# A change to a kernel

A Trainium2 kernel in raw Bass. Each change is traced through the code before it is run; then its result is given, and at the end why.

## The inputs

From the reference program:

~~~python
D_MODEL = 2048
BATCH = 1
SEQ = 256
DEPTH = 1
ATTN_WIDTH = D_MODEL // 2
SSM_WIDTH = D_MODEL - ATTN_WIDTH
HEAD_DIM = 128
N_HEADS = ATTN_WIDTH // HEAD_DIM
ROT_DIM = HEAD_DIM // 4
ROPE_THETA = 500000.0
DILATED_PATTERNS = ((128, 1), (512, 4), (2048, 16))
ATT_BLOCK = 128
SSM_GROUP = 16
N_SSM_GROUPS = SSM_WIDTH // SSM_GROUP
SSM_STATE = 64
DT_MIN = 1e-3
DT_MAX = 1e-1
D_FF = -(-8 * D_MODEL // (3 * 256)) * 256
IN_WIDTH = 3 * ATTN_WIDTH + SSM_WIDTH
RMS_EPS = 1e-6
N_MEM = 256
LRU_WIDTH = D_MODEL
LRU_BLOCKS = 16
LRU_BLOCK_DIM = LRU_WIDTH // LRU_BLOCKS
CONV_WIDTH = 4
LRU_C = 8.0
N_Q_HEADS = 16
N_KV_HEADS = 4
Q_GROUP = N_Q_HEADS // N_KV_HEADS
WINDOW = 128
BLOCK = 128
N_X_HEADS = 4
X_HEAD_DIM = D_MODEL // N_X_HEADS
D_FF_2 = 4 * D_MODEL
N_BRANCH = 3
ROPE_THETA_2 = 10000.0
EPS = 1e-6
SPLITS = (LRU_WIDTH, LRU_WIDTH, N_Q_HEADS * HEAD_DIM, N_KV_HEADS * HEAD_DIM,
          N_KV_HEADS * HEAD_DIM, N_X_HEADS * X_HEAD_DIM, N_BRANCH * D_MODEL)
def setup_inputs(seed=0):
    out = dict(first_inputs(seed))
    for name, value in second_inputs(seed + 1).items():
        if name != "x":
            out[name + "_2"] = value
    return out
def setup_inputs(seed=0):
    import zlib
    import numpy as np
    out = dict(_drawn_inputs(seed))
    spreads = {}
    factors = {'norm1_g': 5.095,
     'a_re': 200.0,
     'log_dt': 2.679,
     'b_re': 12.067,
     'b_im': 12.04,
     'c_re': 11.556,
     'c_im': 12.088,
     'b_glu': 8.0,
     'norm2_g': 2.972,
     'norm_mem_2': 6.925,
     'br_f_2': 200.0,
     'bi_f_2': 190.862,
     'br_b_2': 200.0,
     'bi_b_2': 193.295,
     'attn_sink_2': 176.576,
     'conv_b_2': 8.0,
     'wr_f_2': 4.773,
     'wi_f_2': 2.736,
     'wr_b_2': 4.746,
     'wi_b_2': 2.699,
     'a_im': 3.06,
     'w_br_attn_2': 3.225}
    for name, (base, spread) in spreads.items():
        noise = np.random.default_rng([zlib.crc32(name.encode()), seed]).standard_normal(out[name].shape)
        drawn = base * np.exp(spread * noise) if base else spread * noise
        out[name] = __import__('jax').numpy.asarray(drawn.astype(out[name].dtype))
    for name, factor in factors.items():
        out[name] = (out[name] * factor).astype(out[name].dtype)
    return out
~~~

## The kernel

This version passes the check below. Parts that the changes do not touch are left out, as marked.

~~~python
import math
from contextlib import ExitStack
import numpy as np
import concourse.bass as bass
from concourse import mybir
D = 2048
T = 256
P = 128
KT = D // P
AW = 1024
HD = 128
H1 = AW // HD
# ... lines 13 to 35 left out
class At:
    def __init__(self, reg, k, c):
        self.reg, self.k, self.c = reg, k, c
    def __call__(self, mul=1, add=0):
        c = mul * self.c + add
        if self.reg is None:
# ... lines 42 to 52 left out
def wait(eng, sem, value):
    if not isinstance(value, int) or value > 0:
        eng.wait_ge(sem, value)
def ix(value, n=1):
    return slice(value, value + n) if isinstance(value, int) else bass.ds(value, n)
class Gemm:
    bodies_before = evacs_before = 0
    def __init__(self, w, bodies, unroll=1, blocks=1):
        self.w, self.bodies, self.unroll, self.blocks = w, bodies, unroll, blocks
        self.kt = w.shape[3] // GC
        self.first, self.evacs = Gemm.bodies_before, Gemm.evacs_before
# ... lines 64 to 78 left out
def program(nc, A, out):
# ... lines 80 to 94 left out
    lru_in, lru_gate = Gemm(A["w_lru_in"], 4), Gemm(A["w_lru_gate"], 4)
    in_q2 = Gemm(A["w_in_q2"], 4)
    in_k2, in_v2 = Gemm(A["w_in_k2"], 1), Gemm(A["w_in_v2"], 1)
    in_qm = Gemm(A["w_in_qm"], 4)
# ... lines 99 to 102 left out
    stages += [lru_in, lru_gate, in_q2, in_k2, in_v2, in_qm] + branches + [out2] + [g for pair in ffn2 for g in pair]
    ctx = ExitStack()
    with ctx:
# ... lines 106 to 118 left out
        Q2 = sb("late", [P, 4096])
        WK = sb("work", [P, 4096])
# ... lines 121 to 126 left out
        rms = sb("rms", [P, 2, T])
# ... lines 128 to 137 left out
        def vec(name, a=0, n=None):
            start, size = VEC[name]
            n = size - a if n is None else n
            return vecs[:, start + a:start + a + n] if isinstance(a, int) else vecs[:, bass.ds(a + start, n)]
        def view(buf, at, shape):
            n = int(np.prod(shape))
            v = buf[:, at:at + n]
            return v if len(shape) == 1 else v.rearrange("p (a b) -> p a b", b=shape[1])
        q2, wk = Q2, WK
        fcyc, kcyc, acyc = view(q2, 0, [T]), view(q2, 256, [T]), view(q2, 512, [T])
        sin_t = [view(q2, 768 + 512 * n, [T]) for n in range(2)]
        cos_t = [view(q2, 1024 + 512 * n, [T]) for n in range(2)]
        prod_c, prod_s = view(q2, 1792, [2, T]), view(q2, 2304, [2, T])
        state_g = view(q2, 2816, [2, T])
        state_h = [view(q2, 3328, [2, T]), masks[:, 1, :].rearrange("p (a t) -> p a t", a=2)]
        state_h += [gate_rows[:, n, :].rearrange("p (a t) -> p a t", a=2) for n in range(2)]
        c_stage = view(wk, 2816, [2, P])
        qk_rot, rot_tmp = view(wk, 0, [2, T]), view(wk, 512, [2, T])
        probs, probs_t = view(wk, 1024, [2, T]), view(wk, 1536, [2, T])
        v_stage = view(wk, 2048, [2, P])
        mem_raw = [view(wk, 0, [4, T]), view(wk, 1024, [4, T]), ZP[:, 24:28, :], ZP[:, 28:32, :]]
        b_raw = [view(q2, 0, [PAIRS, 32]), view(q2, 1024, [PAIRS, 32])]
        b_bar = [view(q2, 2048, [PAIRS, 32]), view(q2, 3072, [PAIRS, 32])]
        h_rows = H[:, :, :].rearrange("p a t -> p (a t)").rearrange("p (n d) -> p n d", n=2)
        hg_rows = Q2[:, :].rearrange("p (n d) -> p n d", n=2)
        final_row = ZP[:, KT:KT + UT, :].rearrange("p a t -> p (a t)")
        y_rows = ZP[:, 0:KT, :].rearrange("p a t -> p (a t)").rearrange("p (n d) -> p n d", n=2)
        yg_rows = ZP[:, KT:2 * KT, :].rearrange("p a t -> p (a t)").rearrange("p (n d) -> p n d", n=2)
        post_rows = [view(wk, 0, [D]), view(wk, D, [D])]
# ... lines 167 to 172 stand in the diff
        merged = ZP[:, KT:2 * KT, :].rearrange("p a t -> p (a t)").rearrange("p (n d) -> p n d", n=2)
        q_late = Q2[:, :].rearrange("p (a t) -> p a t", t=T)
        lru_xc = [view(wk, 1792 * n, [T]) for n in range(2)]
        lru_a = [view(wk, 1792 * n + 256, [2, T]) for n in range(2)]
        lru_w = [view(wk, 1792 * n + 768, [2, T]) for n in range(2)]
        lru_i = [view(wk, 1792 * n + 1280, [2, T]) for n in range(2)]
        lru_tmp = [view(wk, 3584, [2, T]), acc[:, :, :]]
        lru_weights = [masks[:, n, :].rearrange("p (m n) -> p m n", m=4) for n in range(2)]
        pos_raw, ang, ang_tmp = wk[:, 0:T], wk[:, 256:512], wk[:, 512:768]
        k2, v2 = view(wk, 0, [4, T]), view(wk, 1024, [2, 4 * P])
        q_rot, scores2 = view(wk, 2048, [T]), view(wk, 2304, [2, T])
        probs2_t, v2_stage = view(wk, 2816, [2, T]), view(wk, 3328, [2, P])
        probs2 = view(wk, 3584, [2, T])
        qm_stage, mk, mv = view(wk, 0, [4, T]), view(wk, 1024, [4, T]), view(wk, 2048, [4, GC])
        m_probs, m_probs_t = view(wk, 3072, [2, T]), view(wk, 3584, [2, T])
        values = ZP[:, 3 * UT:4 * UT, :].rearrange("p a t -> p (a t)").rearrange("p (k c) -> p k c", k=2)
        by_head = ZP[:, :, :].rearrange("p (a b) t -> p b a t", b=H1)
        def heads(h, first, n):
            v = by_head[:, ix(h()), first:first + n, :]
            return v.rearrange("p b a t -> p (b a) t") if n > 1 else v.rearrange("p b a t -> p (b a t)")
        def v_head(h):
            return values[:, :, ix(h(HD), HD)]
# ... lines 195 to 205 left out
        evac = [sem(f"evac{n}") for n in range(2)]
# ... lines 207 to 215 left out
        hi_done, lo_done, mm_done = sem("hi_done"), sem("lo_done"), sem("mm_done")
# ... lines 217 to 233 left out
        u_done, scans_done, dirs_summed, lru_y = sem("u_done"), sem("scans_done"), sem("dirs_summed"), sem("lru_y")
# ... lines 235 to 243 left out
        half_done, scaled, silu_scaled = sem("half_done"), sem("scaled"), sem("silu_scaled")
# ... lines 245 to 252 left out
        def parts_loaded(eng, q, i):
            wait(eng, bu_done, q(4, i - 1))
            step = in_scratch[ix(q()), 32 * i:32 * i + 32]
# ... lines 256 to 260 left out
        def _(sp):
            sp.dma_start(vecs[:, :], A["vecs"]).then_inc(vecs_in, 16)
            first_tile = {in_qk: 0, in_v: 2, mem_k: 3, mem_v: 5}
            def next_parts(g, b, j):
                q, half = b.halved().plus(first_tile[g]), b.c % 2
                if j == 2 and g is in_qk and b() == 0:
# ... lines 267 to 269 left out
                elif j == 1 and not (g is in_qk and b() == 0):
                    parts_loaded(sp, q, 2 * half + 1)
                if j == 5:
                    parts_loaded(sp, q.plus(half), 2 - 2 * half)
            for g in stages:
                if g is mem_k:
                    sp.wait_ge(late_out, 32)
                for b, _ in g.stretches(sp, peel=g in (in_u, in_qk, out_attn)):
                    for j in range(SLOTS):
                        if g is in_u and b() == 0 and j < 4:
                            sp.dma_start(H[:, 4 * j:4 * j + 4, :], A["x"][:, 4 * j:4 * j + 4, :]).then_inc(x_in[j], 16)
                        wait(sp, lo_done, b(SLOTS, SLOTS * g.first + j - RING + 1))
                        sp.dma_start(RAW[:, j % RING:j % RING + 1, 0:g.kt * GC],
                                     g.w[ix(b(2, j // UNITS)), j % UNITS].rearrange("a p n -> p a n"))\
# ... lines 284 to 286 left out
                        if g is out_attn and j % 4 == 2 and 2 * b() + j // 4 < 3:
                            parts_loaded(sp, At(None, 0, 7), 2 * b() + j // 4 + 1)
                        if g in branches and j == 4 and b.c % 2 == 0:
                            wait(sp, evac[1], b(1, g.evacs - 1))
                            sp.dma_start(bias_row[:, :], A["gate_bias_rows"][ix(b.halved()(1, 4 * branches.index(g)))]
# ... lines 292 to 298 left out
        def _(pe):
            def first_of(b):
                return isinstance(b(), int) and b() == 0
            def rows(g, b, j, operands, squared=False, rows_before=False):
# ... lines 303 to 305 left out
                if i == 0 and first_of(block.plus(-(block.c % 2))) and not rows_before:
                    pe.wait_ge(evac[block()], g.evacs)
                elif i == 0:
                    wait(pe, evac[0], block(1, g.evacs - 1))
                    wait(pe, evac[1], block(1, g.evacs - 1))
# ... lines 311 to 326 left out
            def units(g, b, j, operands, tokens_out=False, rows_before=False):
                wait(pe, lo_done, b(SLOTS, SLOTS * g.first + j + 1))
                per = UNITS // g.blocks
                group, i = b.times(g.blocks).plus(j // (2 * per)), j % per
                p = j // per % 2
                if i == 0 and rows_before and j < UNITS:
                    pe.wait_ge(evac[0], g.evacs - 1 + p)
                    pe.wait_ge(evac[1], g.evacs - 1 + p)
                elif i == 0:
                    wait(pe, evac[p], group(1, g.evacs))
                xh, xl, off = operands
                for n in range(2):
                    for k in range(g.kt):
                        kk = off + i * g.kt + k
                        first, end = i == 0 and k == 0, i == per - 1 and k == g.kt - 1
                        o = GP[:, 2 * p + n, 0:T]
                        if tokens_out:
                            cols = slice(k * GC, (k + 1) * GC)
                            wh, wl = HI[:, j % RING, cols], LO[:, j % RING, cols]
                            ah, al = xh[:, kk, n * P:(n + 1) * P], xl[:, kk, n * P:(n + 1) * P]
                            pe.matmul(o, ah, wh, start=first, stop=False)
                            pe.matmul(o, al, wh, start=False, stop=False)
                            mm = pe.matmul(o, ah, wl, start=False, stop=end)
                        else:
                            cols = slice(k * GC + n * P, k * GC + (n + 1) * P)
                            wh, wl = HI[:, j % RING, cols], LO[:, j % RING, cols]
                            pe.matmul(o, wh, xh[:, kk, :], start=first, stop=False)
                            pe.matmul(o, wh, xl[:, kk, :], start=False, stop=False)
                            mm = pe.matmul(o, wl, xh[:, kk, :], start=False, stop=end)
                mm.then_inc(mm_done, 1)
            def unit_pairs(g, b, j, rows_before):
                p = j // UNITS
                wait(pe, lo_done, b(SLOTS, SLOTS * g.first + j + 1))
                if j % UNITS == 0 and rows_before:
                    pe.wait_ge(evac[0], g.evacs - 1 + p)
                    pe.wait_ge(evac[1], g.evacs - 1 + p)
                elif j % UNITS == 0:
                    wait(pe, evac[p], b(1, g.evacs))
                for k in range(g.kt):
                    kk = (j % UNITS) * g.kt + k
                    first, end = j % UNITS == 0 and k == 0, j % UNITS == UNITS - 1 and k == g.kt - 1
                    for n in range(2):
                        cols = slice(k * GC + n * P, k * GC + (n + 1) * P)
                        pe.matmul(GP[:, 2 * p + n, :], HI[:, j % RING, cols], XS[:, kk, :, :].rearrange("p a t -> p (a t)"),
                                  start=first, stop=False)
                    for n in range(2):
                        cols = slice(k * GC + n * P, k * GC + (n + 1) * P)
                        mm = pe.matmul(GP[:, 2 * p + n, 0:T], LO[:, j % RING, cols], XS[:, kk, 0, :], start=False, stop=end)
                mm.then_inc(mm_done, 1)
# ... lines 376 to 391 left out
            def ssm(slot, b, q0):
                q, half = b.halved().plus(q0), b.c % 2
# ... lines 394 to 425 left out
            def rows_spread(n):
                pe.wait_ge(row_diag, n + 1)
                pe.matmul(bank_a[:, 0, :], ones[:, :], rms[:, 1, :], start=True, stop=True).then_inc(row_spread, 1)
# ... lines 429 to 436 left out
            def residual_turned(c, before, source):
                if before:
                    pe.wait_ge(hg_done, c + 1)
                else:
                    pe.wait_ge(evac[0], out_ssm.evacs + c + 1)
                    pe.wait_ge(evac[1], out_ssm.evacs + c + 1)
# ... lines 443 to 454 left out
            for b, _ in in_u.stretches(pe, peel=True):
                for j in range(SLOTS):
# ... lines 457 to 463 left out
                    units(in_u, b, j, x)
            for b, _ in in_qk.stretches(pe, peel=True):
                for j in range(SLOTS):
                    ssm(j, b, 0)
                    units(in_qk, b, j, x)
# ... lines 469 to 473 left out
            for b, _ in mem_k.stretches(pe, peel=True):
                for j in range(SLOTS):
# ... lines 476 to 479 left out
                    units(mem_k, b, j, u, rows_before=first_of(b))
# ... lines 481 to 486 left out
            for b, _ in out_attn.stretches(pe, peel=True):
                for j in range(SLOTS):
# ... lines 489 to 497 left out
                    rows(out_attn, b, j, x, rows_before=True)
            ssm_out(q7)
            for b, _ in glu.stretches(pe, peel=True):
                for j in range(SLOTS):
                    if j < 2:
                        pe.wait_ge(yl_done, (1, 3)[j])
                    units(glu, b, j, (XH, XL, UT), rows_before=True)
# ... lines 505 to 512 left out
            for n, (up, down) in enumerate(ffn1):
                for b, _ in up.stretches(pe, peel=True):
                    for j in range(SLOTS):
                        if n == 0 and first_of(b):
# ... lines 517 to 522 left out
                        unit_pairs(up, b, j, rows_before=first_of(b))
# ... lines 524 to 543 left out
            for b, _ in lru_in.stretches(pe, peel=True):
                for j in range(SLOTS):
                    if first_of(b):
                        if j == 1:
                            residual_turned(3, 4, hg_rows)
                        if j < 4:
# ... lines 550 to 556 stand in the diff
                    lru(j, b, 0)
                    units(lru_gate, b, j, x)
            for b, _ in in_q2.stretches(pe, peel=False):
                for j in range(SLOTS):
                    lru(j, b, 4)
                    units(in_q2, b, j, x)
# ... lines 563 to 572 stand in the diff
                    if slot == 4 * n + 2:
                        wait(pe, rope_done, h(1, H1 + 1))
                        wait(pe, masked, h(1, H1))
                        kv = k2[:, ix(b.halved()()), :].rearrange("p a t -> p (a t)")
                        for t in range(2):
# ... lines 578 to 599 left out
            def memory(slot, b):
                h, half = b.halved(), b.c % 2
                if slot == 6 and half == 0:
# ... lines 603 to 609 left out
                if slot == 3 and half == 1:
# ... lines 611 to 616 left out
                if slot == 5 and half == 1:
# ... lines 618 to 634 left out
            for n, g in enumerate(branches):
                for b, _ in g.stretches(pe, peel=True):
                    for j in range(SLOTS):
# ... lines 638 to 649 left out
                        rows(g, b, j, u if b.c % 2 else x, rows_before=n > 0)
            for b, _ in out2.stretches(pe, peel=True):
                for j in range(SLOTS):
# ... lines 653 to 656 left out
                    rows(out2, b, j, x, squared=True, rows_before=True)
# ... lines 658 to 667 left out
            for n, (up, down) in enumerate(ffn2):
                for b, _ in up.stretches(pe, peel=True):
                    for j in range(SLOTS):
                        if n == 0 and first_of(b):
                            if j == 0:
                                pe.wait_ge(y_sq, 8)
                                pe.wait_ge(evac[1], up.evacs)
# ... lines 675 to 680 left out
                            if j == 7:
                                pe.wait_ge(z_diag, 1)
                                pe.wait_ge(pre_lo, 4)
                                pe.matmul(bank_a[:, 0, :], ones[:, :], rms[:, 1, :], start=True, stop=True).then_inc(z_row, 1)
                        unit_pairs(up, b, j, rows_before=first_of(b))
# ... lines 686 to 699 left out
        def stream(eng, g, split, late, events, tail=None):
            for b, _ in g.stretches(eng, peel=True):
                for j in range(SLOTS):
                    split(g, b, j)
                    if j >= LAG:
                        events(j - LAG, b)
                    elif isinstance(b(), int) and b() == 0:
                        if late:
                            late[0](SLOTS - LAG + j, late[1])
                        if j == LAG - 1 and tail:
                            tail()
                    else:
                        events(SLOTS - LAG + j, b.before())
            return events, At(None, 0, g.bodies - 1)
        @block.scalar
        def _(act):
# ... lines 716 to 720 left out
            def upper(g, b, j):
# ... lines 722 to 733 left out
            def nothing(slot, b):
# ... lines 735 to 769 left out
            def in_u_events(slot, b):
# ... lines 771 to 776 left out
                if slot == 0 and b() == 1:
                    act.wait_ge(evac[1], in_u.evacs + 1)
# ... lines 779 to 827 left out
            def upper_out(h):
                wait(act, pv_done, h(1, 1))
                act.activation(XH[:, ix(h()), :], bank_a[:, 0:1, :], ACT.Copy).then_inc(oh_done, 1)
            def qk_events(slot, b):
                ssm(slot, b, 0)
                if b() == 0 and slot == 0:
                    act.wait_ge(evac[1], in_u.evacs + 2)
# ... lines 835 to 849 left out
            def mem_out(scratch, g, p, b):
                wait(act, evac[p], b(1, g.evacs + 1))
                act.dma_start(scratch[ix(b(2, p))].rearrange("a p k t -> p (a k) t"), mem_stage[p]).then_inc(memkv_out[p], 16)
# ... lines 853 to 890 left out
            def glu_events(slot, b):
                gidx, half = slot // 2, slot // 4
# ... lines 893 to 898 left out
                if slot in (3, 7):
                    act.wait_ge(gated, half + 1)
                    act.activation(UH[:, 4 * half:4 * half + 4, :], ZP[:, UT + 4 * half:UT + 4 * half + 4, :], ACT.Copy)\
                       .then_inc(gh_done, 1)
            late = stream(act, glu, upper, late, glu_events, tail=gelu_y)
# ... lines 904 to 913 left out
            def out_ssm_events(slot, b):
                if slot == 7:
                    for n in range(2):
                        act.wait_ge(evac[n], out_ssm.evacs + b() + 1)
# ... lines 918 to 922 left out
            late = stream(act, out_ssm, upper, late, blocks(out_ssm_events))
            act.wait_ge(ol_done, H1)
            act.dma_start(pos_raw.bitcast(i32), A["positions"]).then_inc(pos_in, 16)
            def half_out(g, b, slot, dst):
                wait(act, mm_done, b(SLOTS, SLOTS * g.first + slot + 1))
                p = slot // 4
                act.activation(dst, GP[:, 2 * p:2 * p + 2, T:2 * T], ACT.Copy).then_inc(half_done, 1)
            def gated_upper(b, first):
                wait(act, act_gated, b(1, first + 1))
                act.activation(UH[:, ix(b(2), 2), :], ZP[:, 6:8, :], ACT.Copy).then_inc(act_hi, 1)
            def up_events(g, first):
                def f(slot, b):
# ... lines 935 to 939 left out
                    if slot in (3, 7):
                        half_out(g, b, slot, ZP[:, 8:10, :])
# ... lines 942 to 951 left out
            def last_down_events(slot, b):
                if slot == 7:
                    for n in range(2):
                        act.wait_ge(evac[n], ffn1[2][1].evacs + b() + 1)
# ... lines 956 to 970 left out
            done = 0
            for n, (up, down) in enumerate(ffn1):
                late = stream(act, up, upper, late, up_events(up, done), tail=last_residual_hi if n == 0 else None)
                late = stream(act, down, upper, late, down_after(up, done, last_down_events if n == 2 else nothing),
                              tail=(second_constants, lru_constants, None)[n])
                done += up.bodies
# ... lines 977 to 988 left out
            def gelu_gate(b):
                wait(act, evac[0], b(1, lru_gate.evacs))
                wait(act, evac[1], b(1, lru_gate.evacs))
                t = gr[:, ix(b(4, -4), 4), :]
                act.activation(t, t, ACT.Gelu_apprx_tanh).then_inc(gr_done, 1)
            def lru(slot, b, before):
                c = b.plus(before)
                if slot == 3:
                    for n in range(2):
                        wait(act, lru_mm, c(2, n + 1))
                        wait(act, scans_done, c(2, n - 1))
# ... lines 1000 to 1004 left out
                if slot == 4:
                    wait(act, lru_y, c(2))
                    for n in range(2):
                        wait(act, sig_gates, c(2, n + 1))
                        for d in range(2):
                            ins = act.activation(lru_w[n][:, d, :], lru_a[n][:, d, :], ACT.Tanh, scale=small[:, 15, ix(c(2, 16 * d + n))])
                    ins.then_inc(gap_done, 1)
                    wait(act, gap_done, c(1, 1))
                    for n in range(2):
                        for d in range(2):
                            ins = act.activation(lru_a[n][:, d, :], lru_a[n][:, d, :], ACT.Exp, scale=small[:, 16, ix(c(2, 16 * d + n))])
# ... lines 1016 to 1025 left out
                if slot == 1 and isinstance(b(), int) and b() == 0:
                    gelu_gate(At(None, 0, 4))
                lru(slot, b, 4)
            def qm_events(slot, b):
                if slot == 5:
# ... lines 1031 to 1043 stand in the diff
                for n in range(2):
                    h = b.times(2).plus(-n)
                    if isinstance(h(), int) and not 0 <= h() < 16:
                        continue
                    if slot == 4 - 4 * n:
# ... lines 1049 to 1057 left out
                    if slot == 7 - 4 * n:
                        wait(act, pv_done, h(1, H1 + 1))
                        act.activation(q_late[:, ix(h()), :], bank_b[:, 0:1, :], ACT.Copy).then_inc(oh_done, 1)
            def v2_head(b, n):
                kv = b.halved() if n == 0 or b.c % 2 else b.plus(-2).halved()
                return v2[:, :, ix(kv(HD), HD)]
            def gates(n, slot, b):
                if slot == 5 and body_before(b, n):
                    (b, n) = body_before(b, n)
                    if b.c % 2 == 0:
                        for t in range(2):
                            wait(act, evac[t], b(1, branches[n].evacs + 1))
                        act.activation(gate_rows[:, :, :], gate_rows[:, :, :], ACT.Sigmoid).then_inc(gate_sig, 1)
            def memory(slot, b):
                h, half = b.halved(), b.c % 2
                if slot == 4 and half == 0:
                    wait(act, scores_done, h(1, HEADS))
                    act.activation(qm_stage[:, :, :], qm[:, ix(h(4), 4), :], ACT.Copy).then_inc(qm_staged, 1)
                if slot == 0 and half == 1:
# ... lines 1077 to 1081 left out
                if slot == 3 and half == 1:
                    wait(act, pt_done, h(1, HEADS + 1))
                    act.activation(m_probs_t[:, :, :], bank_a[:, :, :], ACT.Copy).then_inc(pt_copied, 1)
                if slot == 5 and half == 1:
                    wait(act, pv_done, h(1, HEADS + 1))
                    act.activation(qm[:, ix(h(4, 2), 2), :], bank_y[:, :, :], ACT.Copy)
                    act.activation(qm[:, ix(h(4), 2), :], bank_b[:, :, :], ACT.Copy).then_inc(oh_done, 1)
# ... lines 1089 to 1122 left out
            late = stream(act, branches[0], upper, late, branch_events(0))
            late = stream(act, branches[1], upper, late, branch_events(1), tail=operand(0, q_late, UH))
            late = stream(act, branches[2], upper, late, branch_events(2), tail=operand(1, qm, UH))
            def squares_of(g, source, before):
                def f(slot, b):
                    if g is out2 and slot == 2 and b() == 0:
                        merged_chunk(3)
                    if g is out2 and slot == 5 and b() == 3:
                        act.activation(row_cols[:, 2:3], consts[:, 0:1], ACT.Sqrt, bias=consts[:, 0:1])
                    if slot == 7:
                        for done, n in enumerate((1, 0) if g is out2 else (0, 1)):
                            src = source(b, n)
                            wait(act, y_sq, before + 2 * b() + done)
# ... lines 1136 to 1138 left out
            def in_bank(b, n):
                if n == 1:
                    act.wait_ge(mm_done, SLOTS * (out2.first + b() + 1))
                else:
                    act.wait_ge(evac[0], out2.evacs + b() + 1)
                return GP[:, 2 * (b() % 2) + n, :]
            def in_rows(b, n):
                act.wait_ge(evac[n], ffn2[3][1].evacs + b() + 1)
                return y_rows[:, n, 512 * b():512 * b() + 512]
            late = stream(act, out2, upper, late, squares_of(out2, in_bank, 0))
# ... lines 1149 to 1168 left out
            def squared_upper(b, p, first):
                wait(act, scaled, b(2, done + first + p + 1))
                act.activation(up_square, up_space, ACT.Square).then_inc(up_sq, 1)
                wait(act, up_sq, b(2, first + p + 1))
                act.activation(UH[:, ix(b(4, 2 * p), 2), :], up_square, ACT.Copy).then_inc(up_hi, 1)
# ... lines 1174 to 1197 left out
        def _(dve):
# ... lines 1199 to 1211 left out
            def row(v):
                return v.unsqueeze(1).to_broadcast([P, 2, T])
# ... lines 1214 to 1278 left out
            def input_roots(n):
                dve.wait_ge(in_root, n + 1)
                dst = (rms_col[:, 0, :], row_cols[:, 6:8])[n]
                link(dve.reciprocal(dst, row_cols[:, 4 * n + 2:4 * n + 4]))
                dve.wait_ge(ident_in, 16)
                diagonal(dst).then_inc(row_diag, 1)
            def scaled_out(g, b, slot, dst):
                o = taken(g, b, slot)
                dve.tensor_tensor(dst, o, row(rms[:, 0, :]), ALU.mult).then_inc(evac[slot // 4], 1)
# ... lines 1288 to 1322 left out
            def rotate_in(s, par):
# ... lines 1324 to 1327 left out
                dve.tensor_tensor(prod_s, bank_b[:, :, :], row(sin_t[par]), ALU.mult).then_inc(pq_done, 1)
            def scan_and_rotate_out(s, par):
# ... lines 1330 to 1336 left out
                dve.tensor_tensor(prod_s, state_g, row(sin_t[par]), ALU.mult).then_inc(pq2_done, 1)
# ... lines 1338 to 1354 left out
            def attention(slot, h):
                if slot == 3 and not (isinstance(h(), int) and h() == 0):
                    lower_out(h.before())
                if slot == 1:
# ... lines 1359 to 1363 left out
                    dve.tensor_tensor(qk_rot, qk, row(cos_sin[:, 0, :]), ALU.mult).then_inc(qk_sin, 1)
# ... lines 1365 to 1475 left out
            def glu_events(slot, b):
                if slot in (3, 7):
                    half = slot // 4
                    dve.wait_ge(evac[1], glu.evacs + half + 1)
                    t, y = slice(UT + 4 * half, UT + 4 * half + 4), slice(4 * half, 4 * half + 4)
                    dve.tensor_tensor(ZP[:, t, :], ZP[:, t, :], ZP[:, y, :], ALU.mult).then_inc(gated, 1)
                    dve.wait_ge(gh_done, half + 1)
# ... lines 1483 to 1498 left out
            def halves_added(b, slot, halves, dst, half):
                p = slot // 4
                wait(dve, half_done, b(2, halves + p + 1))
                dve.tensor_tensor(dst, GP[:, 2 * p:2 * p + 2, 0:T], half, ALU.add).then_inc(evac[p], 1)
            def product(g, b, first):
                wait(dve, evac[1], b(1, g.evacs + 1))
                wait(dve, silu_scaled, b(1, first + 1))
                dve.tensor_tensor(ZP[:, 6:8, :], ZP[:, 6:8, :], ZP[:, 4:6, :], ALU.mult).then_inc(act_gated, 1)
            def gated_lower(b, first):
                wait(dve, act_hi, b(1, first + 1))
                dve.tensor_tensor(UL[:, ix(b(2), 2), :], ZP[:, 6:8, :], UH[:, ix(b(2), 2), :].bitcast(f32),
                                  ALU.subtract).then_inc(act_lo, 1)
            def up_events(g, first):
                def f(slot, b):
# ... lines 1513 to 1519 left out
                    if slot in (3, 7):
                        halves_added(b, slot, 2 * first, ZP[:, 2 + slot - 3:4 + slot - 3, :], ZP[:, 8:10, :])
                    if slot == 4:
                        if early:
                            spread_copied(2)
                        wait(dve, evac[0], b(1, g.evacs + 1))
                        dve.tensor_tensor(ZP[:, 2:4, :], ZP[:, 2:4, :], row(rms[:, 0, :]), ALU.mult).then_inc(scaled, 1)
                    if slot == 6:
                        wait(dve, silu_done, b(1, first + 1))
                        dve.tensor_tensor(ZP[:, 4:6, :], ZP[:, 4:6, :], row(rms[:, 0, :]), ALU.mult).then_inc(silu_scaled, 1)
# ... lines 1530 to 1542 left out
            def last_down_events(slot, b):
                if isinstance(b(), int) and b() == 0:
                    last_of_up(slot, ffn1[2][0], ffn1[0][0].bodies + ffn1[1][0].bodies)
                if slot == 7:
# ... lines 1547 to 1550 left out
                    for n in range(2):
                        dve.wait_ge(evac[n], ffn1[2][1].evacs + b() + 1)
# ... lines 1553 to 1587 left out
            done = 0
            for n, (up, down) in enumerate(ffn1):
                late = stream(dve, up, lower, late, up_events(up, done), tail=last_residual_lower if n == 0 else None)
                late = stream(dve, down, lower, late, last_down_events if n == 2 else down_events(up, down, done),
                              tail=(second_constants, lru_constants, None)[n])
                done += up.bodies
            def last_block_lower():
                residual_lower(3, 4, "mix_pre")
            def block_norms(slot):
# ... lines 1597 to 1606 left out
                if slot == 2:
                    dve.wait_ge(mix_root, 1)
                    link(dve.reciprocal(row_cols[:, 6:8], row_cols[:, 6:8]))
                    tt(rms_col[:, 0, :], row_cols[:, 6:8], row_cols[:, 2:4], ALU.mult)
                    diagonal(rms_col[:, 0, :]).then_inc(row_diag, 1)
# ... lines 1612 to 1622 stand in the diff
                    for n in range(2):
                        src = xr[:, ix(c(2, n)), :].rearrange("p a t -> p (a t)")
                        def tap(k):
                            return vec("conv_w", c(2, 16 * k + n), 1)
                        v = lru_xc[n]
# ... lines 1628 to 1641 left out
            def scans(c):
# ... lines 1643 to 1645 left out
                for n in range(2):
                    wait(dve, u_done, c(2, n + 1))
                    dve.tensor_tensor_scan(lru_w[n][:, 0, :], lru_a[n][:, 0, :], lru_i[n][:, 0, :], 0.0, ALU.mult, ALU.add)
                    dve.tensor_tensor_scan(lru_w[n][:, 1, ::-1], lru_a[n][:, 1, ::-1], lru_i[n][:, 1, ::-1], 0.0, ALU.mult, ALU.add)\
                       .then_inc(scans_done, 1)
            def lru_gate_events(slot, b):
                lru(slot, b, 0)
                if slot in (3, 7):
                    scaled_out(lru_gate, b, slot, gr[:, ix(b(4, 2 * (slot // 4)), 2), :])
            def q2_events(slot, b):
                lru(slot, b, 4)
                if slot in (3, 7):
                    scaled_out(in_q2, b, slot, q_late[:, ix(b(4, 2 * (slot // 4)), 2), :])
            def k2_events(slot, b):
                if slot == 0:
                    scans(At(None, 0, 7))
# ... lines 1662 to 1668 stand in the diff
                    dve.tensor_tensor(v2[:, :, GC * p:GC * p + GC], o, col(rms_col[:, 0, :]), ALU.mult).then_inc(evac[p], 1)
            def qm_events(slot, b):
                if slot == 5:
                    wait(dve, lru_hi, b(1, 1))
                    t = ix(b(4), 4)
                    dve.tensor_tensor(UL[:, t, :], gr[:, t, :], UH[:, t, :].bitcast(f32), ALU.subtract).then_inc(lru_lo, 1)
                if slot == 2:
                    wait(dve, evac[1], in_k2.evacs + 1)
                    k, sin = k2[:, ix(b()), :].rearrange("p a t -> p (a t)"), cos_sin[:, 1, :]
                    dve.tensor_tensor(scores2[0:64, 0, :], k[64:128], sin[64:128], ALU.mult)
                    dve.tensor_tensor(scores2[64:128, 0, :], k[0:64], sin[0:64], ALU.mult)
                    dve.tensor_tensor(scores2[:, 1, :], k, cos_sin[:, 0, :], ALU.mult).then_inc(k_cos, 1)
# ... lines 1681 to 1687 stand in the diff
                    if slot == 4 * n:
                        q, sin = q_late[:, ix(h()), :].rearrange("p a t -> p (a t)"), cos_sin[:, 1, :]
                        dve.tensor_tensor(acc[0:64, 0, :], q[64:128], sin[64:128], ALU.mult)
                        dve.tensor_tensor(acc[64:128, 0, :], q[0:64], sin[0:64], ALU.mult)
                        dve.tensor_tensor(q_rot, q, cos_sin[:, 0, :], ALU.mult).then_inc(qk_sin, 1)
# ... lines 1693 to 1718 left out
            def memory(slot, b):
                h, half = b.halved(), b.c % 2
                if slot == 6 and half == 0:
# ... lines 1722 to 1726 left out
                if slot == 1 and half == 1:
# ... lines 1728 to 1731 left out
            def gates(n, slot, b, last=False):
# ... lines 1733 to 1744 left out
                elif slot == (0 if last else 3):
                    wait(dve, gate_sig, c(1, 4 * n + 1))
                    for t in range(2):
                        dst = merged[:, t, ix(c(512), 512)] if n == 0 else gate_rows[:, t, :]
                        dve.tensor_tensor(dst, gate_rows[:, t, :], GP[:, bank + t, :], ALU.mult).then_inc(evac[t], 1)
                if slot == (1 if last else 5) and b.c % 2 and n > 0:
                    for t in range(2):
                        wait(dve, evac[t], b(1, branches[n].evacs + 1))
                    m = merged[:, :, ix(c(512), 512)]
# ... lines 1754 to 1828 left out
            def sum_root():
                dve.wait_ge(z_root, 1)
                link(dve.reciprocal(row_cols[:, 6:8], row_cols[:, 6:8]))
                for n in range(2):
                    ins = dve.tensor_tensor(rms[:, 1, n * P:(n + 1) * P], ident[:, :], row_cols[:, 6 + n:7 + n].to_broadcast([P, P]), ALU.mult)
                ins.then_inc(z_diag, 1)
            def up2_events(g, first):
                def f(slot, b):
                    if slot == 2 and first == 0 and isinstance(b(), int) and b() == 0:
                        sum_root()
                    if slot == 1 and not (isinstance(b(), int) and b() == 0):
                        clipped(g, b.before(), 1)
# ... lines 1841 to 1847 stand in the diff
                    if slot == 5:
                        clipped(g, b, 0)
                    if slot == 7:
                        squared_lower(b, 0, first)
                return f
            def clipped(g, b, p):
                wait(dve, evac[p], b(1, g.evacs + 1))
                dve.scalar_tensor_tensor(up_space, up_space, 0.0, row(rms[:, 0, :]), ALU.max, ALU.mult).then_inc(scaled, 1)
            def squared_lower(b, p, first):
                wait(dve, up_hi, b(2, first + p + 1))
                t = ix(b(4, 2 * p), 2)
                dve.tensor_tensor(UL[:, t, :], up_square, UH[:, t, :].bitcast(f32), ALU.subtract).then_inc(up_lo, 1)
            def down2_events(g, n, up):
                def f(slot, b):
# ... lines 1862 to 1865 left out
                    if slot == 7:
# ... lines 1867 to 1873 left out
                        if n == 3:
                            if b() == 0:
                                dve.wait_ge(z_sq, 2)
                            for t in range(2):
                                dve.wait_ge(evac[t], g.evacs + b() + 1)
# ... lines 1879 to 1881 left out
            late = stream(dve, lru_in, lower, late, lru_in_events, tail=last_block_lower)
            late = stream(dve, lru_gate, lower, late, lru_gate_events)
            late = stream(dve, in_q2, lower, late, q2_events)
            late = stream(dve, in_k2, lower, late, k2_events)
            late = stream(dve, in_v2, lower, late, v2_events)
            late = stream(dve, in_qm, lower, late, qm_events)
# ... lines 1888 to 1890 left out
            late = stream(dve, branches[2], lower, late, branch_events(2), tail=operand(1, qm, UH, UL))
# ... lines 1892 to 1901 left out
        def _(pool):
# ... lines 1903 to 1911 left out
            def cycles(s):
                pool.tensor_tensor(fcyc, steps[:, :], small[:, 6, ix(s())].to_broadcast([P, T]), ALU.mult).then_inc(cyc_half, 1)
                wait(pool, cyc_half, s(1, 1))
                pool.tensor_tensor(kcyc, fcyc, consts[:, 2:3].to_broadcast([P, T]), ALU.add).then_inc(cyc_done, 1)
            def pair(q, i, last=False, last_but_one=False):
# ... lines 1917 to 1921 left out
                if i == 0 and not (isinstance(q(), int) and q() == 0):
                    pool.dma_start(c_stage[:, :, :], A["c_re_im"][ix(q())].rearrange("a p k n -> p (a k) n")).then_inc(cs_in, 16)
# ... lines 1924 to 1946 left out
            def lru(c, gelus, last=False):
# ... lines 1948 to 1950 left out
                if not last:
                    for n in range(2):
                        wait(pool, lru_mm, c(2, n + 1))
                        pool.dma_start(lru_weights[n], A["w_lru_gates"][ix(c(2, 2 + n))].rearrange("a p m n -> p (a m) n"))\
# ... lines 1955 to 1958 left out
                for n in range(2):
                    wait(pool, scans_done, c(2, n + 1))
                    pool.tensor_tensor(lru_w[n][:, 0, :], lru_w[n][:, 0, :], lru_w[n][:, 1, :], ALU.add).then_inc(dirs_summed, 1)
                for n in range(2):
                    wait(pool, dirs_summed, c(2, n + 1))
                    wait(pool, gr_done, gelus)
                    y = gr[:, ix(c(2, n)), :].rearrange("p a t -> p (a t)")
# ... lines 1966 to 2003 left out
def laid_out(i):
# ... lines 2005 to 2047 left out
    for name, (_, n) in VEC.items():
        if name == "sink":
            cols.append(np.broadcast_to(i["attn_sink_2"][0][None, :], (P, n)))
        elif name == "freq":
            half = HD // 2
# ... lines 2053 to 2096 left out
~~~

## The check

Each version is built for the chip and then run in the instruction-level simulator with its race detector on. The run must end, and the outputs must be finite and agree with the reference within bounds. A version can fail by a data race, a semaphore race, a deadlock, NaN or inf, wrong values, a read of memory that it has not written, or a refusal by the build. The simulator fills memory that was never written with NaN and refuses most reads of bytes that still belong to an earlier tile.

## Change 1, to the kernel above

~~~diff
--- before.py
+++ after.py
@@ -167,6 +167,7 @@
         stage_rows = ZP[:, 8:24, :].rearrange("p a t -> p (a t)").rearrange("p (n d) -> p n d", n=2)
         mem_stage = [view(wk, 3072, [2, T]), view(wk, 3584, [2, T])]
         up_space = masks[:, 1, :].rearrange("p (a t) -> p a t", a=2)
+        second_half = view(wk, 2048, [2, T])
         up_half, up_square = view(wk, 0, [2, T]), view(wk, 512, [2, T])
         xr, gr = ZP[:, 0:KT, :], ZP[:, KT:2 * KT, :]
         qm = ZP[:, 0:KT, :]
@@ -550,7 +551,7 @@
                             pe.wait_ge(res_lo, 4 + j + 1)
                         if j == 6:
                             root_spread(1)
-                    units(lru_in, b, j, x, rows_before=first_of(b))
+                    unit_pairs(lru_in, b, j, rows_before=first_of(b))
             pe.wait_ge(row_copied, 2)
             for b, _ in lru_gate.stretches(pe, peel=False):
                 for j in range(SLOTS):
@@ -563,10 +564,13 @@
             for g in (in_k2, in_v2):
                 for b, _ in g.stretches(pe, peel=True):
                     for j in range(SLOTS):
-                        units(g, b, j, x, tokens_out=g is in_v2)
+                        if g is in_k2:
+                            unit_pairs(g, b, j, rows_before=False)
+                        else:
+                            units(g, b, j, x, tokens_out=True)
             for b, _ in in_qm.stretches(pe, peel=True):
                 for j in range(SLOTS):
-                    units(in_qm, b, j, x)
+                    unit_pairs(in_qm, b, j, rows_before=False)
             def local(slot, b):
                 for n in range(2):
                     h = b.times(2).plus(n)
@@ -1031,13 +1035,20 @@
                     wait(act, lru_y, 16)
                     t = ix(b(4), 4)
                     act.activation(UH[:, t, :], gr[:, t, :], ACT.Copy).then_inc(lru_hi, 1)
+                if slot in (3, 7):
+                    half_out(in_qm, b, slot, second_half)
             def lru_in_events(slot, b):
                 if isinstance(b(), int) and b() == 0:
                     block_roots(slot)
+                if slot in (3, 7):
+                    half_out(lru_in, b, slot, second_half)
+            def k2_events(slot, b):
+                if slot in (3, 7):
+                    half_out(in_k2, b, slot, second_half)
             late = stream(act, lru_in, upper, late, lru_in_events, tail=last_block_hi)
             late = stream(act, lru_gate, upper, late, lru_gate_events)
             late = stream(act, in_q2, upper, late, q2_events)
-            late = stream(act, in_k2, upper, late, nothing)
+            late = stream(act, in_k2, upper, late, k2_events)
             late = stream(act, in_v2, upper, late, nothing)
             late = stream(act, in_qm, upper, late, qm_events)
             def local(slot, b):
@@ -1612,11 +1623,15 @@
                 if slot == 3:
                     spread_copied(3)
                     dve.memset(small[:, 23, 5:6], 0.0).then_inc(row_copied, 2)
+            def halves_scaled(g, b, slot, halves, dst):
+                halves_added(b, slot, halves, dst, second_half)
+                wait(dve, evac[slot // 4], b(1, g.evacs + 1))
+                dve.tensor_tensor(dst, dst, row(rms[:, 0, :]), ALU.mult)
             def lru_in_events(slot, b):
                 if isinstance(b(), int) and b() == 0:
                     block_norms(slot)
                 if slot in (3, 7):
-                    scaled_out(lru_in, b, slot, xr[:, ix(b(4, 2 * (slot // 4)), 2), :])
+                    halves_scaled(lru_in, b, slot, 2 * done, xr[:, ix(b(4, 2 * (slot // 4)), 2), :])
             def lru(slot, b, before):
                 c = b.plus(before)
                 if slot == 0:
@@ -1662,7 +1677,7 @@
                 if slot == 3:
                     dve.wait_ge(lru_y, 16)
                 if slot in (3, 7):
-                    scaled_out(in_k2, b, slot, k2[:, 2 * (slot // 4):2 * (slot // 4) + 2, :])
+                    halves_scaled(in_k2, b, slot, 2 * done + 8, k2[:, 2 * (slot // 4):2 * (slot // 4) + 2, :])
             def v2_events(slot, b):
                 if slot in (3, 7):
                     o, p = taken(in_v2, b, slot), slot // 4
@@ -1681,7 +1696,7 @@
                     wait(dve, k_cos, b(1, 1))
                     dve.tensor_tensor(k, scores2[:, 0, :], scores2[:, 1, :], ALU.add).then_inc(k_roped, 1)
                 if slot in (3, 7):
-                    scaled_out(in_qm, b, slot, qm[:, ix(b(4, 2 * (slot // 4)), 2), :])
+                    halves_scaled(in_qm, b, slot, 2 * done + 10, qm[:, ix(b(4, 2 * (slot // 4)), 2), :])
             def local(slot, b):
                 for n in range(2):
                     h = b.times(2).plus(n)
@@ -1841,7 +1856,7 @@
                     if slot == 3 and not (isinstance(b(), int) and b() == 0):
                         squared_lower(b.before(), 1, first)
                     if slot in (3, 7):
-                        halves_added(b, slot, 2 * done + first, up_space, up_half)
+                        halves_added(b, slot, 2 * done + 18 + first, up_space, up_half)
                     if slot == 4 and first == 0 and isinstance(b(), int) and b() == 0:
                         dve.wait_ge(z_row, 1)
                         link(dve.tensor_copy(rms[:, 0, :], bank_a[:, 0, :]))
~~~

### Trace

1. Hunks in order.
- New view `second_half = view(wk, 2048, [2, T])`, which is wk columns 2048 to 2560.
- PE: `lru_in`, `in_k2` and `in_qm` go from `units` to `unit_pairs`. The latter fills all 512 columns of GP banks 2p and 2p+1. `in_v2` keeps `units` with `tokens_out=True`.
- ACT: `half_out` at slots 3 and 7 of those three gemms copies `GP[:, 2p:2p+2, T:2T]` into `second_half` and increments `half_done`.
- DVE: `halves_scaled` waits `half_done`, adds, increments `evac[p]`, waits `evac[p]`, and multiplies by `rms` in place.
- DVE up2: the `half_done` base goes from `2 * done + first` to `2 * done + 18 + first`.

2. Is the new `half_done` arithmetic right? `lru_in` has 4 bodies with two copies each, giving 8. `in_k2` has 1 body, giving 2. `in_qm` has 4 bodies, giving 8. The bases are 2*done, +8 and +10, and the total is 18. Body 0 slot 3 of `lru_in` waits 2*done+1, and body 3 slot 7 waits 2*done+8. In `in_k2` the values are +9 and +10. In `in_qm` they run from +11 to +18. The up2 base of +18 matches.

3. PE side. `unit_pairs` issues WH·(XH|XL) at N=512 fp32, exactly one 2 KiB bank, then WL·XH onto columns 0:T. Only the first matmul per bank has `start=first`, and it covers the whole bank. Columns T:2T therefore carry WH·XL, and ACT extracts them. The sum equals the former three products. The waits are the same as in `units` for one block: `rows_before` waits on both evacs, otherwise `evac[p]` at `b(1, g.evacs)`. For `in_k2` at j=0 that is `evac[0] >= in_k2.evacs`, as before. DVE raises `evac[p]` only after `half_done`, so bank reuse also covers the ACT read.

4. Do ACT and DVE touch one GP bank together? ACT reads T:2T, increments `half_done`, and DVE waits on it before reading 0:T. The Trainium skill's PSUM page says any two engines on one bank and quadrant collide, so this order matters. The wait in `halves_added` supplies it.

5. Operand legality. ACT reads PSUM and writes SBUF. The DVE add takes one PSUM input and one SBUF input, and the multiply takes two SBUF inputs. All start at partition 0. These are fine.

6. The multiply in `halves_scaled` carries no increment, while `evac[p]` already fired on the unscaled sum. Is there a reader on the bare evac? `qm_events` slot 2 waits `evac[1]` at `in_k2.evacs + 1` and reads `k2[:, ix(b()), :]` on the same DVE queue. For b=0 that is k2[0], scaled at `in_k2` slot 3. Slot 7's waited add and its multiply come between. For b=2 and b=3, whole bodies of waited work come between. The `lru` reads of xr for c=0 touch chunks 0 and 1, scaled in body 0 of `lru_in`, with three bodies between. `qm` is read by ACT only in the branches. No immediate reader is printed, and the waits in the left-out lru lines cannot be judged.

7. What else lives in wk 2048 to 2560? From the views:
- `post_rows[1]` covers 2048 to 4096.
- `lru_a[1]` covers 1792+256 = 2048 to 2560.
- `q_rot` covers 2048 to 2304.
- `scores2` covers 2304 to 2816, so `scores2[:, 0, :]` is 2304 to 2560.
- `mv` starts at 2048 in the branches.

8. `lru_in`: the first copy waits for unit 3 of body 0. PE waits `res_lo` up to 8 before that unit, after `residual_turned(3, ...)` waited on the row work. The uses of `post_rows` are left out. No conflict is shown.

9. `in_k2`: DVE reads `lru_a[1]` in `scans(At(None, 0, 7))` at event slot 0. ACT overwrites it at slot 3 after `mm_done` for unit 3, and that needs `lo_done` for split 3. In `stream`, DVE does `split(g, b, j)` and then `events(j - LAG, b)`, so event 0 follows split LAG. If LAG is 2, the scans precede split 3 and the write is ordered. If LAG is 3, split 3 comes first and nothing orders them. DVE has `dve.wait_ge(lru_y, 16)` at slot 3, but ACT's `k2_events` has no such wait. LAG's value is not printed, so this place stays open.

10. `in_qm`: DVE event slot 2 of every body writes `scores2[:, 0, :]` in two partition halves, increments `k_cos`, waits, and reads it into `k`. ACT event slot 3 writes `second_half`, whose second row is exactly columns 2304 to 2560. Which wait puts the DVE work first? `half_out` has only `wait(act, mm_done, b(SLOTS, SLOTS * g.first + slot + 1))`. For body 0 slot 3, that is unit 3 of `in_qm`. Unit 3 needs `lo_done` through split 3. DVE runs event 2 after split 2+LAG. LAG is at least 1, since tails run at `j == LAG - 1`, so split 3 comes before event 2. `mm_done` of unit 3 therefore says nothing about the rope.

11. Could ACT be held by another path? It reaches event 3 at j = 3+LAG, after `upper` of that slot. A usual HI or RAW ring wait looks back to an earlier split or unit. Even `lo_done` of split 2+LAG would be too early, because event 2 comes after that split. Of the waits on `lo_done`, only one on split 3+LAG or later would cover it, and `upper` of that slot cannot hold it: DVE's lower half subtracts the upper half that ACT is producing there. ACT's `qm_events` shows no wait on `k_cos` or `k_roped`.

12. Is the opposite order forced? DVE at event 2 waits only `evac[1]` at `in_k2.evacs + 1` and `k_cos`, neither of which concerns ACT's copy. So ACT may write row 1 of `second_half` before, during or after DVE writes and reads `scores2[:, 0, :]`. Body 0: DVE is at j=2+LAG and ACT at j=3+LAG, with nothing between. A middle body, b=2, is the same with k2[2], and so is b=3. If ACT is early, DVE's rope term destroys the correction. If it lands mid-rope, k is spoiled.

13. Reuse of `second_half` itself: slot 7's copy follows unit 7 and so split 7, while DVE reads slot 3's copy after split 3+LAG. That is ordered for LAG up to 3, the same spacing as the ffn copies.

14. Weighing: counts, bank order and operands hold. The overlap of `second_half` with `scores2` in `in_qm` is unordered for every possible LAG, and that with `lru_a[1]` in `in_k2` may be too. Both are SBUF accesses by ACT and DVE that nothing orders. Wrong values could only follow from this race. The forecast is a data race.

Verdict before the run: it fails with a data race (chance of passing: 8 in 100).

### Result

The version failed with a data race.

~~~text
RaceCondition: Single-core race (core 0)
WRITE(work) without proper synchronization with prior op READ(work) which is DVE instruction #1386, but this WRITE is only synchronized with DVE instructions through #1381.
Prior Instruction I-22767 : DVE TensorScalarPtr wait:S[u_done]>=16 out=[dt.float32@work_set+2560:[[4096, 128], [1, 256]]] in=[dt.float32@work_set+2048:[[4096, 128], [1, 256]], 0, dt.float32@work_set+3072:[[4096, 128], [1, 256]]] op0=AluOpType.mult reverse0=False op1=AluOpType.add reverse1=False apply_transpose=False is_tensor_scalar_addr=False is_scalar_tensor_tensor=True is_tensor_tensor_scan=True negate_second_output=False 
Current Instruction I-18332 : ACT Activation wait:S[mm_done]>=540 out=[dt.float32@work_set+2048:[[4096, 128], [1, 512]]] in=[dt.float32@gemm_psum_set+256:[[2048, 128], [512, 2], [1, 256]], 0, 1, 0] func=ActivationFunctionType.Copy  update:S[half_done]++1
~~~

## Trying a fix

The message names the `in_k2` overlap that step 9 left open. The prior reader is DVE's `scans(At(None, 0, 7))`: `u_done` 16, output 2560 (`lru_w[1]`), inputs 2048 (`lru_a[1]`) and 3072 (`lru_i[1]`). ACT's `half_out` into `second_half` overwrites 2048 to 2560, holding only `mm_done` 540; its knowledge of DVE ends at #1381, before scan #1386. The new call in ACT's `k2_events` set it off. ACT must know that the last scans are over: `lru_y` 16 follows them through `scans_done` and Pool's sums, and DVE already waits for it at slot 3. Steps 10 to 12 show the same slip against `scores2` in `in_qm`; there the idle `probs2_t`, 2816 to 3328, avoids the rope's bytes, and ACT's earlier `lru_y` wait covers its old lru contents.

~~~diff
--- before.py
+++ after.py
@@ -1037,5 +1037,5 @@
                     act.activation(UH[:, t, :], gr[:, t, :], ACT.Copy).then_inc(lru_hi, 1)
                 if slot in (3, 7):
-                    half_out(in_qm, b, slot, second_half)
+                    half_out(in_qm, b, slot, probs2_t)
             def lru_in_events(slot, b):
                 if isinstance(b(), int) and b() == 0:
@@ -1045,4 +1045,5 @@
             def k2_events(slot, b):
                 if slot in (3, 7):
+                    act.wait_ge(lru_y, 16)
                     half_out(in_k2, b, slot, second_half)
             late = stream(act, lru_in, upper, late, lru_in_events, tail=last_block_hi)
@@ -1624,6 +1625,6 @@
                     spread_copied(3)
                     dve.memset(small[:, 23, 5:6], 0.0).then_inc(row_copied, 2)
-            def halves_scaled(g, b, slot, halves, dst):
-                halves_added(b, slot, halves, dst, second_half)
+            def halves_scaled(g, b, slot, halves, dst, half=second_half):
+                halves_added(b, slot, halves, dst, half)
                 wait(dve, evac[slot // 4], b(1, g.evacs + 1))
                 dve.tensor_tensor(dst, dst, row(rms[:, 0, :]), ALU.mult)
@@ -1697,5 +1698,5 @@
                     dve.tensor_tensor(k, scores2[:, 0, :], scores2[:, 1, :], ALU.add).then_inc(k_roped, 1)
                 if slot in (3, 7):
-                    halves_scaled(in_qm, b, slot, 2 * done + 10, qm[:, ix(b(4, 2 * (slot // 4)), 2), :])
+                    halves_scaled(in_qm, b, slot, 2 * done + 10, qm[:, ix(b(4, 2 * (slot // 4)), 2), :], probs2_t)
             def local(slot, b):
                 for n in range(2):
~~~

ACT now writes `second_half` in `in_k2` only after the last scans and sums, and `in_qm` leaves the rope's columns alone. DVE reaches the scans before its own `lru_y` wait, so no circular wait is expected. Semaphore counts and allocated space stay the same. The first attention use of `probs2_t` likely follows DVE's last read through q's rope and the scores. Left-out users of work and the multiply without an increment remain the risk; a pass is likely. Chance of passing: 82 in 100.

The patched version passed the check.

The run confirms that the patched version passes the check; it was not run on a chip. The patch cures the `in_k2` fault: ACT waits for `lru_y` before its copy, and repeats that wait at slot 7. It was tested only together with the move to `probs2_t`, so neither hunk is proven alone. The try guessed where it put `lru_y` after Pool's sums and called `probs2_t` idle: the increment of `lru_y` and parts of the attention are left out.

## Why change 1 failed

The deciding rule comes from the message: a compute instruction's write must be synchronised with every earlier read of its bytes by another engine. Before the change ACT ran `nothing` in `in_k2`, so it had no write there to order; DVE's own writes came after its `lru_y` wait at slot 3. A chip would be exposed too (not run): the Trainium skill's "Trainium Architecture — The Big Picture" says engines run in parallel and only semaphores order them.

The trace in hindsight. Steps 10 to 12 decided the forecast, but through `scores2` in `in_qm`, not the reported pair. Step 9 had that pair and left it open because LAG is not printed. The message settles that place: split 3 did not order the scans, so LAG is likely 3 or more.

The `in_qm` overlap, columns 2304 to 2560, recounts correctly, and no printed wait orders it; the stopped run did not show it. The patched version lacks it: `probs2_t` covers 2816 to 3328, while `scores2` ends at 2816.

One detail of step 3 is false, without effect on the verdict: in the first body of `lru_in` at j=4, `units` waited only on `evac[1]`, while `unit_pairs` with `rows_before` also waits for `evac[0]` at `g.evacs`. The list of views in step 7 is incomplete: `v_stage`, columns 2048 to 2304, also lies there, and the verdict does not rest on it. Steps 6, 8, 9 and 11 rested partly on left-out lines, step 11 on `upper` behaving in the usual way.

To carry over. When a new staging buffer is placed over scratch views and filled by another engine in a delayed event, check for each gemm that uses it that the write is ordered, directly or through another engine, after every earlier access of the overlapping views, including leftovers of the previous stage, and before every later one; of the other engines' accesses, a matmul count proves only what the tensor engine had waited for before that matmul, and what those waits imply.
